# A change to a kernel

A Trainium2 kernel in raw Bass. Each change is traced through the code before it is run; then its result is given, and at the end why.

## The inputs

From the reference program:

~~~python
D_MODEL = 1024
BATCH = 1
SEQ = 512
DEPTH = 2
DEC_BATCH = 8
DEC_SEQ = 8
PAST_LEN = 512
PAGE_SIZE = 128
N_MIXERS = 2
N_FOX_LAYERS = (DEPTH + 1) // 2
N_MLSTM_LAYERS = DEPTH // 2
FOX_HEADS = 16
FOX_HEAD_DIM = D_MODEL // FOX_HEADS
FOX_Q_BLOCK = 128
FOX_IN = 3 * D_MODEL + FOX_HEADS
MLSTM_HEADS = 8
MLSTM_DV = D_MODEL // MLSTM_HEADS
MLSTM_DK = MLSTM_DV // 2
MLSTM_CHUNK = 64
MLSTM_IN = 2 * MLSTM_HEADS * MLSTM_DK + 2 * D_MODEL + 2 * MLSTM_HEADS
MOE_GROUPS = 4
MOE_EXPERTS_PER_GROUP = 8
MOE_EXPERTS = MOE_GROUPS * MOE_EXPERTS_PER_GROUP
MOE_TOP_K = 2
MOE_HIDDEN = 256
RMS_EPS = 1e-6
F32 = jnp.float32
kernel_name = 'hybrid_fox_mlstm_hmoe_step'
~~~

The reference program's inputs, by name, type and shape:

~~~text
x_prompt: float32 [1, 512, 1024]
x_sample: float32 [8, 8, 1024]
cache_k: float32 [1, 40, 128, 16, 64]
cache_v: float32 [1, 40, 128, 16, 64]
cache_logf: float32 [1, 40, 128, 16]
page_table: int32 [8, 4]
state_C: float32 [1, 8, 8, 64, 128]
state_n: float32 [1, 8, 8, 64]
state_m: float32 [1, 8, 8]
norm_mix: float32 [2, 1024]
norm_ffn: float32 [2, 1024]
norm_final: float32 [1024]
fox_w_in: float32 [1, 1024, 3088]
fox_b_f: float32 [1, 16]
fox_w_out: float32 [1, 1024, 1024]
mlstm_w_in: float32 [1, 1024, 3088]
mlstm_b_i: float32 [1, 8]
mlstm_b_f: float32 [1, 8]
mlstm_head_norm: float32 [1, 8, 128]
mlstm_w_out: float32 [1, 1024, 1024]
moe_w_group: float32 [2, 1024, 4]
moe_b_group: float32 [2, 4]
moe_w_router: float32 [2, 1024, 32]
moe_b_router: float32 [2, 32]
moe_w_gate: float32 [2, 32, 1024, 256]
moe_w_up: float32 [2, 32, 1024, 256]
moe_w_down: float32 [2, 32, 256, 1024]
~~~

## The kernel

This version passes the check below. Parts that the changes do not touch are left out, as marked.

~~~python
from contextlib import ExitStack
import numpy as np
import concourse.bass as bass
from concourse import mybir
F32 = mybir.dt.float32
I32 = mybir.dt.int32
U32 = mybir.dt.uint32
ALU = mybir.AluOpType
ACT = mybir.ActivationFunctionType
AX = mybir.AxisListType.X
P = 128
D = 1024
KC = D // P
PROMPT, SB, SS = 512, 8, 8
SAMP = SB * SS
NT = PROMPT // P + 1
TOK = PROMPT + SAMP
ROWS = [P] * (NT - 1) + [SAMP]
FH, FD = 16, 64
PAIRS = FH // 2
# ... lines 21 to 37 left out
CONSTS = [("ident", P), ("fold4", FH), ("neg_causal", P), ("neg_causal_t", P), ("before", P), ("ones", PAST + SS),
# ... lines 39 to 47 left out
FOX = [("qT", PAIRS * TOK), ("kT", PAIRS * TOK), ("v", NT * D), ("kpg", NPAGE * D), ("vpg", NPAGE * D),
       ("dbias", 2 * (PAST + SAMP)), ("qbd", SB * PAIRS * 32), ("kS", PAIRS * SAMP), ("negS", SAMP),
       ("sc", 6 * PROMPT), ("spread", PROMPT), ("tri", 4 * TRI[NT - 1])]
# ... lines 51 to 54 left out
def constants():
    c = {n: np.zeros((P, w), np.float32) for n, w in CONSTS}
    i, r = np.arange(P)[:, None], np.arange(P)[None, :]
    c["ident"][:] = i == r
# ... lines 59 to 79 left out
    c["fold"][:] = i % SLOT == np.arange(LG)[None, :]
    return np.concatenate([c[n] for n, _ in CONSTS], 1)
class Chain:
    def __init__(self, eng, sem, base=0):
        self.eng, self.sem, self.base, self.n = eng, sem, base, 0
    def step(self, ins):
        self.n += 1
        return ins.then_inc(self.sem, 1)
    def wait(self):
        self.eng.wait_ge(self.sem, self.base + self.n)
    def __call__(self, ins):
        self.step(ins)
        self.wait()
def trunk(nc, i, o):
    with ExitStack() as ctx:
        def lasting(name):
            return ctx.enter_context(nc.semaphore(name))
        phases = []
        sets = [[lasting(f"set{n}_{k}") for k in range(SET)] for n in range(2)]
        taken = []
        def sem(name):
            while len(taken) <= len(phases):
                taken.append([])
            taken[len(phases)].append(name)
            return sets[len(phases) % 2][len(taken[len(phases)]) - 1]
        def sb(name, shape, dt=F32, where=ctx):
            return where.enter_context(nc.sbuf_tensor(name, shape, dt))
        ps = ctx.enter_context(nc.psum_tensor("ps", [P, 8, 512], F32))
        psf = ps[:].rearrange("p b n -> p (b n)")
# ... lines 109 to 114 stand in the diff
        cst = sb("cst", [P, CW])
        x = sb("x", [P, NT, D])
        rows = sb("rows", [P, NT, D])
        turned = sb("turned", [P, KC, TOK])
        gains = sb("gains", [P, 4, KC])
        sq = sb("sq", [P, NT])
        ms = sb("ms", [P, NT])
        rstd = sb("rstd", [P, NT])
        half = sb("half", [P, 1])
        small_m = sb("small_m", [MH, 2 + SB])
        bi, bf_m, m0T = small_m[:, 0:1], small_m[:, 1:2], small_m[:, 2:2 + SB]
        share = [sb(f"share{j}", [P, NT]) for j in range(2)]
        def const(name, p=P):
            at, w = OFFSET[name]
            return cst[0:p, at:at + w]
        ident = const("ident")
        passed = lasting("passed")
        def alone(eng):
            eng.sem_inc(passed, 1)
        back_in = [[lasting(f"back_in{layer}_{n}") for n in range(NT)] for layer in range(2)]
        out_in, x_again = [lasting(f"out_in{c}") for c in range(KC)], lasting("x_again")
        W0_AT = 2 * 8 * D - SB * NPAGE
        back = []
        gl_in, last_gain = lasting("gl_in"), []
        BEGUN = ((0, 1), (0, 2))
        def project_tile(pe, layer, w, n, chunks):
            for c in chunks:
                pe.wait_ge(out_in[c], 16 * (layer + 1))
                for half in range(2):
                    pe.matmul(ps[:, 2 * n + half, :], turned[:, c, n * P:(n + 1) * P], w[:, c, half * 512:half * 512 + 512],
                              start=(c == 0), stop=False)
        def idle_products(pe, count, bank):
            for _ in range(count):
                pe.matmul(ps[:, bank, :], ident, const("ones")[:, 0:512], start=True, stop=True)
# ... lines 149 to 165 left out
        def fox():
# ... lines 167 to 172 left out
            qT = part("qT").rearrange("p (c t) -> p c t", c=PAIRS)
            kT = part("kT").rearrange("p (c t) -> p c t", c=PAIRS)
# ... lines 175 to 188 left out
        def fox_project(pages, arena, qT, kT, v, tri):
# ... lines 190 to 218 left out
            halves = turned[:].rearrange("p c (u t) -> p c u t", u=2)
# ... lines 220 to 276 left out
            def load_gain(eng, layer, k, landed):
                g = i["norm_ffn" if k else "norm_mix"]
                eng.dma_start(gains[:, 2 * layer + k, :], g[layer, :].rearrange("(p c) -> p c", c=KC)).then_inc(landed, 16)
# ... lines 280 to 355 left out
            def weight_sums(eng, ch, unit, before_third=None):
                B, (T1, T2, T4) = operands(unit)
                pieces = [slice(0, KH)] if before_third is None else [slice(c, c + 1) for c in range(KH)]
                for out, left, right in ((T1, B[0][1], B[0][0]), (T2, B[1][1], T1), (T4, B[1][0], T2), (B[0][1], B[1][1], B[0][1])):
                    if out is T2 or out is T4:
                        ch.wait()
                    if out is B[0][1] and before_third is not None:
                        eng.wait_ge(before_third, 1)
                    for c in pieces:
                        ch.step(eng.tensor_tensor(out[:, c], left[:, c], right[:, c], ALU.subtract))
                ch.wait()
            def keys(pe, g):
# ... lines 368 to 370 left out
                for c in range(KC):
                    for half in range(2):
                        mm = pe.matmul(ps[:, 2 * (g % 3) + half, 0:HT], wblk[:, g // 4, c, (g % 4) * P:(g % 4 + 1) * P],
                                       turned[:, c, half * HT:(half + 1) * HT], start=(c == 0), stop=(c == KC - 1))
                mm.then_inc(k_done, 1)
            def flip(pe, at):
# ... lines 377 to 381 left out
                for c in range(KC):
                    mm = pe.transpose(ps2[:, 1 + at % 3, c * P:c * P + r], rows[0:r, n, c:D:KC], ident[0:r, 0:r])
                mm.then_inc(flipped, 1)
            def gates_half(pe, half):
                for c in range(KC):
                    g = c % GTILES
                    mm = pe.matmul(ps[g * GW:(g + 1) * GW, 6 + half, 0:HT], wf[:, c, :], turned[:, c, half * HT:(half + 1) * HT],
# ... lines 389 to 397 left out
            def first_half(pe, half):
                for c in range(KC):
                    mm = pe.matmul(ps[:, half, 0:HT], wblk[:, 0, c, 0:P], turned[:, c, half * HT:(half + 1) * HT],
# ... lines 401 to 403 left out
            def turn_past(pe, b):
                if b >= 2:
                    pe.wait_ge(past_kept, b - 1)
                for g in range(NPAGE):
                    mm = pe.transpose(ps[0:FH, 6 + b % 2, g * P:(g + 1) * P], lf_pages[:, b * NPAGE + g, :], ident)
                mm.then_inc(past_turned, 1)
            def turn_keys(pe, n):
# ... lines 411 to 413 left out
                for p in range(PAIRS):
                    mm = pe.transpose(ps2[0:r, 2 + n % 2, p * P:(p + 1) * P], kT[:, p, n * P:n * P + r], ident)
# ... lines 416 to 427 left out
            def pe_(pe):
                pe.wait_ge(ident_in, 16)
                for _ in range(9):
                    pe.matmul(ps[:, 0, 0:P], ident, ident, start=True, stop=True)
# ... lines 432 to 446 left out
                for unit in range(K_UNITS):
# ... lines 448 to 459 left out
                    if unit == 0:
                        pe.wait_ge(lf_ready, 1)
                        for n, r in enumerate(ROWS):
                            mm = pe.transpose(ps[0:r, 6, n * FH:(n + 1) * FH], lf[:, n * P:n * P + r], ident[0:FH, 0:FH])
# ... lines 464 to 527 left out
            def scale_of(unit):
                return FD ** -0.5 if unit >= K_UNITS + V_UNITS else 1.0
            def unit_copies(act, unit):
                x_bank, y_bank, _ = banks(unit)
                wide = 512 if unit in (K_UNITS, K_UNITS + 1) else HT
                for k, (dst, bank) in enumerate(zip(kept_parts(unit), (x_bank, y_bank, x_bank))):
# ... lines 534 to 536 left out
                    act.activation(dst, ps[:, bank, 0:wide], ACT.Copy, scale=scale_of(unit)).then_inc(copied, 1)
                act.wait_ge(product, 7 * unit + 7)
                for dst, cols in places(unit, 1, 0):
                    ins = act.activation(dst, ps[:, x_bank, cols], ACT.Copy, scale=scale_of(unit))
# ... lines 541 to 550 left out
            def keep_sample_values(act):
                act.wait_ge(sv_done, 1)
                for blk in range(2):
                    act.activation(v[0:SAMP, L, blk * 512:blk * 512 + 512], ps[blk * SAMP:(blk + 1) * SAMP, 2 + blk, :], ACT.Copy
                                   ).then_inc(v_kept, 1)
            def act_(act):
# ... lines 557 to 566 left out
                for g in range(2):
                    act.wait_ge(k_done, g + 1)
                    act.activation(kT[:, g, 0:PROMPT].rearrange("d (h t) -> d h t", h=2), ps[:, 2 * g:2 * g + 2, 0:HP], ACT.Copy)
                    act.activation(kT[:, g, PROMPT:TOK].rearrange("d (h t) -> d h t", h=2), ps[:, 2 * g:2 * g + 2, HP:HT], ACT.Copy
# ... lines 571 to 657 left out
                    unit_sum(dve, 2, k)
                dve.memset(v[SAMP:P, L, :], 0.0)
                dve.wait_ge(negs_out, 32)
                dve.wait_ge(negc_out, 16)
                keep_keys(0)
                keep_keys(1)
                unit_sum(dve, K_UNITS, 0)
                keep_keys(2)
                unit_sum(dve, K_UNITS, 1)
                keep_keys(3)
                unit_sum(dve, K_UNITS, 2)
                keep_keys(4)
                for unit in range(K_UNITS + 1, K_UNITS + V_UNITS + Q_UNITS):
                    for k in range(3):
                        unit_sum(dve, unit, k)
            phases.append(dict(sp=sp_, pool=pool_, pe=pe_, act=act_, dve=dve_))
        def load_page(sp, cache, dst, pages, b, g, landed):
            page = sp.value_load(pages[0:1, NPAGE * b + g:NPAGE * b + g + 1], min_val=0, max_val=cache.shape[1] - 1)
            sp.dma_start(dst[:, g, :], cache[0, bass.ds(page, 1)].rearrange("a p h d -> p (a h d)")).then_inc(landed, 16)
        def fox_attention(part, qT, kT, v, pages, w0):
            QT_ = NT - 1
            STEPS = PAIRS * QT_
            W = PAST + SAMP
            tri = part("tri").rearrange("p (u h k) -> p u h k", u=2, h=2)
            spread = part("spread")
            sc = part("sc").rearrange("p (u k) -> p u k", u=6)
            flat = rows[:].rearrange("p n d -> p (n d)")
            pT = flat[:, 0:2 * QT_ * PROMPT].rearrange("p (h k q) -> p h k q", h=2, k=QT_)
            pa = ExitStack()
# ... lines 687 to 692 stand in the diff
            kpg = [part("kpg").rearrange("p (g n) -> p g n", g=NPAGE), x[:, 0:NPAGE, :],
                   part("qT", NPAGE * D).rearrange("p (g n) -> p g n", g=NPAGE)]
            vpg = [t.rearrange("p (g n) -> p g n", g=NPAGE)
                   for t in (part("vpg"), part("kT", NPAGE * D), part("sc", NPAGE * D))]
            RING = len(kpg)
            dbias = part("dbias").rearrange("p (u k) -> p u k", u=2)
            qbd = part("qbd").rearrange("p (b h c) -> p b h c", b=SB, h=PAIRS)
            kS = part("kS").rearrange("p (h t) -> p h t", h=PAIRS)
            negS = part("negS")
            KT_ = flat[:, 0:PAIRS * PAST].rearrange("p (c t) -> p c t", c=PAIRS)
            later = part("tri")[:, 6 * PROMPT:]
            pr = later[:, 0:2 * W].rearrange("p (u k) -> p u k", u=2)
            prT = later[:, 2 * W:2 * W + (NPAGE + 1) * P].rearrange("p (g q) -> p g q", q=P)
            d_o = later[:, 2 * W + (NPAGE + 1) * P:2 * W + (NPAGE + 1) * P + 4 * FD]
            tri_in = [[sem(f"tri_in{u}_{t}") for t in range(QT_)] for u in range(2)]
            masked, s_done, m_done = sem("pa_masked"), sem("pa_s_done"), sem("pa_m_done")
# ... lines 709 to 714 stand in the diff
            kt_done, kt_kept = sem("dkt_done"), [sem("dkt_kept_a"), sem("dkt_kept_v")]
            ds_done, dtopped, dp_ready = sem("ds_done"), sem("d_topped"), sem("dp_ready")
            db_ready = sem("db_ready")
            dt_done, dt_kept, dts_kept, zero_d = sem("dt_done"), sem("dt_kept"), sem("dts_kept"), sem("d_zero")
            do_done, dinverted, do_kept, dot_done, dot_kept = (sem("do_done"), sem("d_inverted"), sem("do_kept"),
                                                               sem("dot_done"), sem("dot_kept"))
            PREP = 6
            def sp_(sp):
                def pair_rows(p):
                    for t in range(QT_):
                        if p >= 2:
                            sp.wait_ge(m_done, 2 * (QT_ * (p - 2) + t + 1))
                        tri_rows(sp, tri, p, t, tri_in[p % 2][t])
                def past_rows(b):
                    if b >= 2:
# ... lines 730 to 735 stand in the diff
                    pair_rows(p)
                    if p - 2 < NPAGE:
                        load_page(sp, i["cache_k"], kpg[0], pages, 0, p - 2, k_in[0])
                    else:
# ... lines 740 to 751 stand in the diff
                        keys_in(b + 1)
                    past_rows(b)
                def w_chunk(c):
                    sp.dma_start(w0[:, c, :], i["fox_w_out"][0][c * P:(c + 1) * P, :]).then_inc(out_in[c], 16)
                sp.wait_ge(kt_done, PAIRS * (SB - 1))
                w_chunk(0)
                w_chunk(1)
                sp.wait_ge(do_done, SB - 1)
                for c in range(2, 6):
                    w_chunk(c)
                sp.wait_ge(dtopped, SB)
                w_chunk(6)
                w_chunk(7)
                sp.wait_ge(kt_done, PAIRS * SB)
                for n in range(NT - 1):
                    sp.dma_start(x[:, n, :], i["x_prompt"][0, n * P:(n + 1) * P, :]).then_inc(x_again, 16)
                sp.dma_start(x[0:SAMP, NT - 1, :], i["x_sample"].rearrange("b s d -> (b s) d")).then_inc(x_again, 16)
            def pool_(pool):
                def masks(p):
                    for t in range(QT_):
                        pool.wait_ge(tri_in[p % 2][t], 16 * ((p + 1) // 2))
                        mask_rows(pool, tri, p, t, masked)
                masks(1)
                for p in range(2, PAIRS):
                    masks(p)
                    if p - 2 < NPAGE:
                        load_page(pool, i["cache_v"], vpg[0], pages, 0, p - 2, v_in[0])
                pool.wait_ge(masked, QT_ * (PAIRS - 1))
                ch = Chain(pool, dec_own)
                ch(pool.memset(qbd, 0.0))
                for h in range(2):
                    r = slice(h * FD, (h + 1) * FD)
                    for j in range(2):
                        at = 16 * j + 8 * h
                        ch(pool.tensor_copy(qbd[r, :, j:PAIRS:2, at:at + SS].rearrange("d b g s -> d g b s"),
                                            qT[r, j:PAIRS:2, PROMPT:TOK].rearrange("d g (b s) -> d g b s", s=SS)))
# ... lines 788 to 791 left out
                    for g in range(NPAGE):
                        load_page(pool, i["cache_v"], vpg[b % RING], pages, b, g, v_in[b % RING])
                for b in range(SB):
                    if b >= 2:
                        pool.wait_ge(dtopped, b - 1)
                    pool.tensor_tensor(dbias[:, b % 2, PAST:].rearrange("p (c s) -> p c s", s=SS),
                                       const("dec_mask")[:, b * SAMP:(b + 1) * SAMP].rearrange("p (c s) -> p c s", s=SS),
                                       negS[:, b * SS:(b + 1) * SS].unsqueeze(1).broadcast_to([P, SB, SS]), ALU.add
                                       ).then_inc(db_ready, 1)
                    if b == 1:
                        pool.wait_ge(s_done, STEPS)
                        values_in(1)
                        pool.wait_ge(o_kept, PAIRS)
                        values_in(2)
                    if b >= 2 and b + 1 < SB:
                        pool.wait_ge(do_done, b - 1)
                        values_in(b + 1)
            def scores(pe, s):
                p, t = divmod(s, QT_)
                if s >= 2:
                    pe.wait_ge(m_done, 2 * (s - 1))
                for h in range(2):
                    r = slice(h * FD, (h + 1) * FD)
                    mm = pe.matmul(ps[:, 2 * (s % 2) + h, 0:(t + 1) * P], qT[r, p, t * P:(t + 1) * P], kT[r, p, 0:(t + 1) * P],
                                   start=True, stop=True)
                mm.then_inc(s_done, 1)
            def turn_weights(pe, s):
                t = s % QT_
                for h in range(2):
# ... lines 821 to 826 stand in the diff
            def values(pe, p, k):
# ... lines 828 to 847 stand in the diff
                    if n >= 4:
                        pe.wait_ge(kt_kept[p % 2], (n - 4) // 2 + 1)
                    for g in range(NPAGE):
                        mm = pe.transpose(ps[:, p % 4, g * P:(g + 1) * P], kpg[b % RING][:, g, p * P:(p + 1) * P], ident)
                    mm.then_inc(kt_done, 1)
            def d_turn_weights(pe, b):
                pe.wait_ge(dp_ready, b + 1)
                if b:
                    pe.wait_ge(dot_kept, 2 * b)
                else:
                    pe.wait_ge(o_kept, PAIRS)
                for g in range(NPAGE):
                    pe.transpose(ps[:, 6, g * P:(g + 1) * P], pr[:, b % 2, g * P:(g + 1) * P], ident)
                pe.transpose(ps[0:SAMP, 7, 0:P], pr[:, b % 2, PAST:W], ident).then_inc(dt_done, 1)
            def d_values(pe, b):
                pe.wait_ge(dt_kept, b + 1)
                pe.wait_ge(dts_kept, b + 1)
                pe.wait_ge(v_in[b % RING], 64 * (b // RING + 1))
                if b:
                    pe.wait_ge(do_kept, b)
                for k in range(NPAGE + 1):
                    for g in range(4):
                        src = vpg[b % RING][:, k, :] if k < NPAGE else v[:, NT - 1, :]
                        mm = pe.matmul(ps[32 * g:32 * g + 32, 7, P:P + 4 * FD], prT[:, k, 32 * g:32 * g + 32],
                                       src[:, 4 * FD * g:4 * FD * (g + 1)], start=(k == 0), stop=(k == NPAGE))
                mm.then_inc(do_done, 1)
            def d_scores(pe, b):
                for u in range(2):
                    pe.wait_ge(kt_kept[u], 4 * b + 4)
                if b:
                    pe.wait_ge(dtopped, b)
                else:
# ... lines 880 to 885 stand in the diff
                            p = 2 * g + j
                            mm = pe.matmul(ps[32 * g:32 * g + 32, bank, 0:keys.shape[2]], qbd[:, b, p, :], keys[:, p, :],
                                           start=(j == 0), stop=(j == 1))
                mm.then_inc(ds_done, 1)
            def begin(pe, c):
                for n in BEGUN[0]:
                    project_tile(pe, 0, w0, n, [c])
            def d_turn_out(pe, b):
                pe.wait_ge(do_kept, b + 1)
                for t in range(2):
                    mm = pe.transpose(ps[:, 6, t * P:(1 + t) * P], d_o[:, t * P:(t + 1) * P], ident)
                mm.then_inc(dot_done, 1)
            def pe_(pe):
                scores(pe, 0)
                for s in range(STEPS + 2):
                    if s + 1 < STEPS:
                        scores(pe, s + 1)
                    if s == STEPS + 1:
                        pe.wait_ge(m_done, 2 * STEPS)
                        pe.wait_ge(k_in[0], 64)
                        d_turn_keys(pe, 0, range(0, 4))
# ... lines 907 to 920 stand in the diff
                        turn_weights(pe, s - 1)
                for b in range(SB + 1):
                    if 0 < b < SB:
                        pe.wait_ge(k_in[b % RING], 64 * (b // RING + 1))
                        d_turn_keys(pe, b, range(0, 4))
                    if b:
                        d_turn_weights(pe, b - 1)
                    if b == SB:
                        begin(pe, 1)
                    if b < SB:
                        d_turn_keys(pe, b, range(4, PAIRS))
                    if b:
                        d_values(pe, b - 1)
                    if b < SB:
                        d_scores(pe, b)
                    if b == SB - 1:
                        begin(pe, 0)
                    elif b == SB:
                        begin(pe, 2)
                    if b:
                        d_turn_out(pe, b - 1)
                begin(pe, 3)
            def keep_turned(eng, s, h):
                p, t = divmod(s, QT_)
                eng.wait_ge(t_done, 2 * s + h + 1)
                if p:
                    eng.wait_ge(pv_done, QT_ * (p - 1) + t + 1)
                dst = pT[:, h, 0:t + 1, t * P:(t + 1) * P]
                src = ps[:, 4 + h, 0:(t + 1) * P].rearrange("p (k q) -> p k q", q=P)
                if h:
                    eng.tensor_copy(dst, src).then_inc(t_kept[1], 1)
                else:
                    eng.activation(dst, src, ACT.Copy).then_inc(t_kept[0], 1)
            def act_(act):
                def soft(s):
                    t = s % QT_
                    for h in range(2):
                        n = 2 * s + h
# ... lines 959 to 977 stand in the diff
                        if b:
                            act.wait_ge(ds_done, b)
                        else:
                            act.wait_ge(pv_done, QT_ * PAIRS)
                    act.activation(KT_[:, p, :], ps[:, p % 4, :], ACT.Copy).then_inc(kt_kept[0], 1)
                def d_soft(b):
                    act.wait_ge(dtopped, b + 1)
                    act.activation(pr[:, b % 2, :], pr[:, b % 2, :], ACT.Exp, bias=dnegtop[:, b:b + 1], scale=-1.0,
                                   accum_out=dtotal[:, b:b + 1]).then_inc(dp_ready, 1)
                def d_keep_weights(b):
                    act.wait_ge(dt_done, b + 1)
                    if b:
                        act.wait_ge(do_done, b)
                    act.activation(prT[:, 0:NPAGE, :], ps[:, 6, :].rearrange("p (g q) -> p g q", q=P), ACT.Copy
                                   ).then_inc(dt_kept, 1)
                for b in range(SB + 1):
                    if b < SB:
                        d_keep_keys(b, 0)
                    if b:
                        d_soft(b - 1)
                    if b < SB:
                        d_keep_keys(b, 2)
                        d_keep_keys(b, 4)
                    if b:
                        d_keep_weights(b - 1)
                    if b < SB:
                        d_keep_keys(b, 6)
            def dve_(dve):
                def maximum(s):
                    p, t = divmod(s, QT_)
                    w = (t + 1) * P
                    if p:
                        dve.wait_ge(masked, QT_ * (p - 1) + t + 1)
                    dve.wait_ge(s_done, s + 1)
                    for h in range(2):
                        n = 2 * s + h
                        if n >= 6:
                            dve.wait_ge(t_done, n - 5)
                        dve.tensor_tensor_reduce(sc[:, n % 6, 0:w], ps[:, 2 * (s % 2) + h, 0:w], tri[:, (p + 1) % 2, h, TRI[t]:TRI[t] + w],
                                                 -1.0, -NEG, ALU.add, ALU.min, negm[:, n:n + 1]).then_inc(m_done, 1)
                def invert(p):
                    n = 2 * QT_ * p
# ... lines 1020 to 1028 stand in the diff
                    if 2 <= s < STEPS + 2:
                        keep_turned(dve, s - 2, 1)
                    if s >= 5 and s % QT_ == 1:
                        invert((s - 5) // QT_)
                    if s < STEPS:
                        maximum(s)
                output(PAIRS - 1)
                dve.memset(prT[SAMP:P, NPAGE, :], 0.0).then_inc(zero_d, 1)
                dve.wait_ge(zero_d, 1)
                def d_keep_keys(b, p):
                    dve.wait_ge(kt_done, PAIRS * b + p + 1)
                    if b and p == 1:
                        dve.wait_ge(ds_done, b)
                    elif p == 1:
                        dve.wait_ge(pv_done, QT_ * PAIRS)
                    dve.tensor_copy(KT_[:, p, :], ps[:, p % 4, :]).then_inc(kt_kept[1], 1)
                def d_maximum(b):
                    dve.wait_ge(ds_done, b + 1)
                    dve.wait_ge(db_ready, b + 1)
                    dve.wait_ge(db_in[b % 2], 16 * (b // 2 + 1))
                    if b >= 2:
                        dve.wait_ge(dt_done, b - 1)
                    dve.tensor_tensor_reduce(pr[:, b % 2, :], psf[:, 4 * 512:4 * 512 + W], dbias[:, b % 2, :], -1.0, -NEG,
                                             ALU.add, ALU.min, dnegtop[:, b:b + 1]).then_inc(dtopped, 1)
                def d_invert(b):
                    dve.wait_ge(dp_ready, b + 1)
                    dve.reciprocal(drinv[:, b:b + 1], dtotal[:, b:b + 1]).then_inc(dinverted, 1)
                def d_keep_new_weights(b):
                    dve.wait_ge(dt_done, b + 1)
                    if b:
                        dve.wait_ge(do_done, b)
                    dve.tensor_copy(prT[0:SAMP, NPAGE, :], ps[0:SAMP, 7, 0:P]).then_inc(dts_kept, 1)
                def d_keep_out(b):
                    dve.wait_ge(do_done, b + 1)
                    dve.wait_ge(dinverted, b + 1)
                    if b:
                        dve.wait_ge(dot_done, b)
                    dve.tensor_scalar(d_o, ps[:, 7, P:P + 4 * FD], drinv[:, b:b + 1], None, ALU.mult).then_inc(do_kept, 1)
                def d_place(b):
                    dve.wait_ge(dot_done, b + 1)
                    for h in range(2):
                        r = slice(h * FD, (h + 1) * FD)
                        src = ps[r, 6, SS * h:SS * h + SS]
                        src = bass.AP(src.tensor, src.offset, [src.ap[0], [32, 4], [P + 16, 2], [1, SS]])
                        dve.tensor_copy(turned[r, :, PROMPT + b * SS:PROMPT + (b + 1) * SS].rearrange("d (g t) q -> d g t q", t=2),
# ... lines 1074 to 1094 left out
            pa.close()
        def out_and_experts(layer, w):
# ... lines 1097 to 1105 left out
            spare = turned[:].rearrange("p c t -> p (c t)")
# ... lines 1107 to 1117 left out
            both = sb(tag + "both", [P, NT + 1, EXP], where=mx)
# ... lines 1119 to 1142 left out
            both_ready, rank_done, sel_ready, src_done = sem(tag + "both"), sem(tag + "rank"), sem(tag + "sel"), sem(tag + "src")
# ... lines 1144 to 1156 left out
            def used(eng):
                eng.wait_ge(index_ready, 3)
                return eng.value_load(ctl[0:1, MORE:MORE + 1], min_val=0, max_val=MORE)
# ... lines 1160 to 1270 left out
            def multiply_out(pe):
                for c in range(KC):
                    pe.wait_ge(out_in[c], 16 * (layer + 1))
                    for n in range(L):
                        if n in BEGUN[layer] and c < KC // 2:
                            continue
                        for half in range(2):
                            mm = pe.matmul(ps[:, 2 * n + half, :], turned[:, c, n * P:(n + 1) * P],
# ... lines 1279 to 1282 left out
                for c in range(KC):
                    for half in range(2):
                        mm = pe.matmul(ps[half * SAMP:(half + 1) * SAMP, half, :], turned[:, c, PROMPT:TOK],
                                       w[:, c, half * 512:half * 512 + 512], start=(c == 0), stop=(c == KC - 1))
                mm.then_inc(multiplied, 1)
            def flip(pe, n):
# ... lines 1289 to 1296 left out
                for c in range(KC):
                    mm = pe.transpose(ps2[:, (1, 2, 1, 2, 0)[n], c * P:c * P + r], rows[0:r, n, c:D:KC], ident[0:r, 0:r])
                mm.then_inc(flipped, 1)
            def logits(pe, n):
                r = ROWS[n]
                pe.wait_ge(gained, n + 1)
                for c in range(KC):
                    half = c % 2
                    mm = pe.matmul(psf[half * SLOT:(half + 1) * SLOT, 6 * 512 + n * P:6 * 512 + n * P + r], wr[:, c, :],
                                   turned[:, c, n * P:n * P + r], start=(c < 2), stop=(c >= KC - 2))
# ... lines 1307 to 1332 left out
            def turn_rows(pe, p, s):
                for c in range(KC):
                    mm = pe.transpose(psf[:, c * P:(c + 1) * P], xg[:, s, c:D:KC], ident)
# ... lines 1336 to 1347 left out
            def turn_hidden(pe, p):
                for m in range(2):
                    mm = pe.transpose(ps[:, 4, m * P:(m + 1) * P], hid[:, m:HID:2], ident)
# ... lines 1351 to 1427 left out
            def scale(act, n):
                r = ROWS[n]
                act.wait_ge(rooted, n + 1)
                act.activation(rows[0:r, n, :], x[0:r, n, :], ACT.Copy, scale=rstd[0:r, n:n + 1]).then_inc(scaled, 1)
# ... lines 1432 to 1434 left out
            def keep_hidden(act, p):
                act.wait_ge(at_done, p + 1)
                act.activation(aT[p % 2], ps[:, 4, 0:2 * P].rearrange("p (m t) -> p m t", t=P), ACT.Copy).then_inc(at_kept, 1)
            def keep_rows_act(act, p, s):
                act.wait_ge(y_done, p + 1)
                act.activation(y[:, s, 0:512], ps[:, 5, :], ACT.Copy).then_inc(y_kept_a, 1)
# ... lines 1441 to 1475 left out
            def keep_gained(dve, n):
                r = ROWS[n]
                dve.wait_ge(flipped, n + 1)
                dve.tensor_tensor(turned[:, :, n * P:n * P + r],
# ... lines 1480 to 1640 left out
        def mlstm_project(qT, kT, knat, vaug, og, nat, carryb, C, qs, ws, tri01, negg_dram, small, zone):
# ... lines 1642 to 1668 left out
            v_done, v_kept, o_done, o_kept = sem("mv_done"), sem("mv_kept"), sem("mo_done"), sem("mo_kept")
# ... lines 1670 to 1736 left out
            def narrow(pe, g, k, bank, done):
                for c in range(KC):
                    for half in range(2):
                        mm = pe.matmul(ps[:, bank + half, 0:HT], wblk[k % 3][:, c, g * P:(g + 1) * P],
                                       turned[:, c, half * HT:(half + 1) * HT], start=(c == 0), stop=(c == KC - 1))
                mm.then_inc(done, 1)
            def turn_keys(pe, n):
# ... lines 1744 to 1746 left out
                for p in range(MPAIRS):
                    mm = pe.transpose(ps[0:r, 6 + n % 2, p * P:(p + 1) * P], kT[:, p, n * P:n * P + r], ident)
                mm.then_inc(kn_done, 1)
            def turn_gates(pe):
                pe.wait_ge(exped, 1)
                pe.wait_ge(kn_kept, NT)
                for n, r in enumerate(ROWS):
                    for k, src in enumerate((a, enm, wk)):
                        pe.transpose(ps[0:r, 6, (n * 4 + k) * MH:(n * 4 + k + 1) * MH], src[:, n * P:n * P + r], ident[0:MH, 0:MH])
                pe.transpose(ps[0:SAMP, 6, ((NT - 1) * 4 + 3) * MH:NT * 4 * MH], wint, ident[0:MH, 0:MH])
# ... lines 1757 to 1762 left out
                pe.transpose(ps[:, 7, 32:32 + SB * MPAIRS], nT, ident[0:SB * MPAIRS, 0:SB * MPAIRS]).then_inc(nat_done, 1)
# ... lines 1764 to 1771 left out
            def wide(pe, first, done, kept):
                for m in range(2 * L):
# ... lines 1774 to 1779 left out
                    for c in range(KC):
                        mm = pe.matmul(ps[:, m % 4, :], turned[:, c, n * P:(n + 1) * P], wblk[k % 3][:, c, :],
# ... lines 1782 to 1789 left out
                for c in range(KC):
                    for blk in range(2):
                        mm = pe.matmul(ps[blk * SAMP:(blk + 1) * SAMP, 4 + blk, :], turned[:, c, PROMPT:TOK],
                                       wblk[(first + blk) % 3][:, c, :], start=(c == 0), stop=(c == KC - 1))
                mm.then_inc(done, 1)
            def gates_half(pe, half):
                for c in range(KC):
                    g = c % GTILES
                    mm = pe.matmul(ps[g * GW:(g + 1) * GW, 6 + half, 0:HT], wg[:, c, :], turned[:, c, half * HT:(half + 1) * HT],
# ... lines 1799 to 1808 left out
            def first_half(pe, half, chunks):
                for c in chunks:
                    mm = pe.matmul(ps[:, 4 + half, 0:HT], wblk[0][:, c, 0:P], turned[:, c, half * HT:(half + 1) * HT],
# ... lines 1812 to 1814 left out
            def flip(pe, n):
# ... lines 1816 to 1819 left out
                for c in range(KC):
                    mm = pe.transpose(ps2[:, n % 2, c * P:c * P + r], rows[0:r, n, c:D:KC], ident[0:r, 0:r])
                mm.then_inc(flipped, 1)
            def pe_(pe):
# ... lines 1824 to 1853 left out
                wide(pe, 4, o_done, o_kept)
            def act_(act):
# ... lines 1856 to 1864 left out
                for g in range(4):
                    act.wait_ge(k_done, g + 1)
                    bank = 2 * ((g + 2) % 3)
                    act.activation(kT[:, g, :].rearrange("d (h t) -> d h t", h=2), ps[:, bank:bank + 2, 0:HT], ACT.Copy
# ... lines 1869 to 1871 left out
                for g in range(4):
                    act.wait_ge(q_done, g + 1)
                    bank = 2 * ((g + 6) % 3)
                    act.activation(qT[:, g, :].rearrange("d (h t) -> d h t", h=2), ps[:, bank:bank + 2, 0:HT], ACT.Copy,
                                   scale=MK ** -0.5).then_inc(q_kept, 1)
                for n, r in enumerate(ROWS):
                    act.wait_ge(kn_done, n + 1)
                    act.activation(knat[0:r, n, :], ps[0:r, 6 + n % 2, :], ACT.Copy).then_inc(kn_kept, 1)
                for m in range(2 * L):
                    blk, n = divmod(m, L)
                    act.wait_ge(o_done, m + 1)
                    act.activation(og[:, n, blk * 512:blk * 512 + 512], ps[:, m % 4, :], ACT.Sigmoid).then_inc(o_kept, 1)
# ... lines 1884 to 1887 left out
                for blk in range(2):
                    act.activation(og[0:SAMP, L, blk * 512:blk * 512 + 512], ps[blk * SAMP:(blk + 1) * SAMP, 4 + blk, :], ACT.Sigmoid
                                   ).then_inc(o_kept, 1)
            def scale(act, n):
                r = ROWS[n]
                act.wait_ge(rooted, n + 1)
                act.activation(rows[0:r, n, :], x[0:r, n, :], ACT.Copy, scale=rstd[0:r, n:n + 1]).then_inc(scaled, 1)
            def dve_(dve):
# ... lines 1896 to 1900 left out
                def keep(n):
                    r = ROWS[n]
                    dve.wait_ge(flipped, n + 1)
                    dve.tensor_tensor(turned[:, :, n * P:n * P + r], ps2[:, n % 2, :].rearrange("p (c t) -> p c t", t=P)[:, :, 0:r],
# ... lines 1905 to 1983 left out
                for k in range(2 * L):
                    blk, n = divmod(k, L)
                    dve.wait_ge(o_kept, k + 1)
# ... lines 1987 to 1994 left out
                for blk in range(2):
                    dve.wait_ge(o_kept, 2 * L + blk + 1)
# ... lines 1997 to 2000 left out
        def mlstm():
# ... lines 2002 to 2017 left out
            negg_dram = nc.dram_tensor("negg_rows", (MH, TOK), F32, kind="Internal").ap()
# ... lines 2019 to 2031 left out
        def mlstm_cells(qT, kT, knat, vaug, og, nat, carryb, C, qs, ws, tri01, negg_dram, zone, w1):
# ... lines 2033 to 2207 left out
            def flip(pe, p):
# ... lines 2209 to 2214 left out
                for h in range(2):
                    for t in range(KT):
                        mm = pe.transpose(ps[:, 2 + h, t * P:(t + 1) * P], rows_[:, t, h, :], ident)
                mm.then_inc(f_done, 1)
            def flip_samples(pe):
                pe.wait_ge(sst_ready, 1)
                pe.wait_ge(w_ready, PER_PAIR + 4)
                for h in range(MH):
                    mm = pe.transpose(ps[:, 2, h * SAMP:(h + 1) * SAMP], staged[R, 1, h * MV:(h + 1) * MV], ident[R, R])
# ... lines 2224 to 2244 left out
            def pe_(pe):
# ... lines 2246 to 2264 left out
                pe.transpose(ps[0:NN, 7, 0:P], nn[:], ident).then_inc(nn_turned, 1)
# ... lines 2266 to 2300 left out
            def keep_flipped(act, p):
                act.wait_ge(f_done, p + 1)
                act.activation(turned[:, 2 * p:2 * p + 2, 0:PROMPT], ps[:, 2:4, :], ACT.Copy).then_inc(f_kept, 1)
            def act_(act):
                exps(act, 0, range(KT))
                act.wait_ge(cp_done, 1)
                for u in range(2):
                    ins = act.activation(cp[:, 2 * u:2 * u + 2, :], ps[:, 6 + u, :].rearrange("p (c v) -> p c v", v=256)[:, :, 0:A], ACT.Copy)
# ... lines 2309 to 2315 left out
                act.activation(n_rows[:], ps[0:NN, 7, 0:P], ACT.Copy).then_inc(nn_kept, 1)
                for p in range(1, MPAIRS + 1):
# ... lines 2318 to 2323 left out
                    if p == 1:
                        act.wait_ge(sf_done, 1)
                        act.activation(turned[:, :, PROMPT:TOK], ps[:, 2, :].rearrange("p (h t) -> p h t", t=SAMP), ACT.Copy
# ... lines 2327 to 2459 left out
        def run(eng, who):
            for n, phase in enumerate(phases):
                if who == phase.get("clears", "pool") and n:
                    for s in sets[(n - 1) % 2][0:len(taken[n - 1])]:
                        eng.sem_clear(s)
                if who in phase:
                    phase[who](eng)
                eng.drain().then_inc(together, 1)
                if who == "sp" and "late" in phase:
                    phase["late"](eng)
                eng.wait_ge(together, 5 * (n + 1))
                alone(eng)
# ... lines 2472 to 2486 left out
OUTS = [("y_prompt", (1, PROMPT, D)), ("y_sample", (SB, SS, D)),
        ("k_prompt", (1, 1, PROMPT, FH, FD)), ("v_prompt", (1, 1, PROMPT, FH, FD)), ("logf_prompt", (1, 1, PROMPT, FH)),
        ("k_sample", (1, SB, SS, FH, FD)), ("v_sample", (1, SB, SS, FH, FD)), ("logf_sample", (1, SB, SS, FH)),
        ("C_prompt", (1, 1, MH, MK, MV)), ("n_prompt", (1, 1, MH, MK)), ("m_prompt", (1, 1, MH)),
        ("C_sample", (1, SB, MH, MK, MV)), ("n_sample", (1, SB, MH, MK)), ("m_sample", (1, SB, MH))]
def kernel(**inputs):
# ... lines 2493 to 2496 left out
    for name, a in dict(inputs, consts=constants()).items():
        a = np.ascontiguousarray(a)
        arrays["in_" + name] = a
        ins[name] = nc.dram_tensor("in_" + name, a.shape, mybir.dt.from_np(a.dtype), kind="ExternalInput").ap()
    for name, shape in OUTS:
        outs[name] = nc.dram_tensor("out_" + name, shape, F32, kind="ExternalOutput").ap()
# ... lines 2503 to 2505 left out
~~~

## The check

Each version is built for the chip and then run in the instruction-level simulator with its race detector on. The run must end, and the outputs must be finite and agree with the reference within bounds. A version can fail by a data race, a semaphore race, a deadlock, NaN or inf, wrong values, a read of memory that it has not written, or a refusal by the build. The simulator fills memory that was never written with NaN and refuses most reads of bytes that still belong to an earlier tile. The race detector takes semaphore waits and drains, with what follows from them, as order. Queue order serves between TensorE's matmuls and transposes, except in the row-tile case below; on another engine it does not order a compute instruction's write after an earlier compute instruction's read, whatever the distance. It also counts as data races, when nothing orders them, two engines on one PSUM bank and 32-partition quadrant, reads included; two matmuls from different row tiles of one tiling mode into one bank and quadrant; and two Pool instructions in which different Q7 cores both read or both write the same 16 partitions, the cores being counted from each operand's start partition. A wait on an engine's compute instruction covers its earlier compute instructions. Most reads of SBUF or PSUM bytes last written under another tensor's name are refused, padding included.

## Change 1, to the kernel above

~~~diff
--- before.py
+++ after.py
@@ -109,6 +109,7 @@
         ps2 = ps[:].rearrange("p (c b) n -> p c (b n)", b=2)
         h_dram = [nc.dram_tensor(f"h_rows{n}", (TOK, D), F32, kind="Internal").ap() for n in range(2)]
         y_dram = nc.dram_tensor("expert_rows", (2 * TOK, D), F32, kind="Internal").ap()
+        rinv_dram = nc.dram_tensor("rinv_rows", (PAIRS, 2 * (NT - 1), P), F32, kind="Internal").ap()
         negc_dram = nc.dram_tensor("negc_rows", (FH, PROMPT), F32, kind="Internal").ap()
         negs_dram = nc.dram_tensor("negs_rows", (FH, SB, PAST), F32, kind="Internal").ap()
         negs_new_dram = nc.dram_tensor("negs_new_rows", (FH, SB * SS), F32, kind="Internal").ap()
@@ -687,6 +688,7 @@
             negm = sb("pa_negmax", [P, 2 * STEPS], where=pa)
             rsum = sb("pa_sum", [P, 2 * STEPS], where=pa)
             rinv = sb("pa_inv", [P, 2 * STEPS], where=pa)
+            rb_rows = sb("pa_rb", [2 * QT_, P], where=pa)
             dnegtop = sb("dnegtop", [P, SB], where=pa)
             dtotal = sb("dtotal", [P, SB], where=pa)
             drinv = sb("drinv", [P, SB], where=pa)
@@ -709,6 +711,7 @@
             p_ready, t_done, t_kept = sem("pa_p_ready"), sem("pa_t_done"), [sem("pa_t_kept_a"), sem("pa_t_kept_v")]
             inverted, pv_done, rb_done, rb_kept, o_kept = (sem("pa_inverted"), sem("pa_pv_done"), sem("pa_rb_done"),
                                                             sem("pa_rb_kept"), sem("pa_o_kept"))
+            rb_out, rb_in = sem("pa_rb_out"), sem("pa_rb_in")
             dec_in, dec_own = sem("dec_in"), sem("dec_own")
             k_in, v_in = [sem(f"dk_in{u}") for u in range(RING)], [lasting(f"dv_in{u}") for u in range(RING)]
             db_in = [sem("db_in0"), sem("db_in1")]
@@ -730,6 +733,16 @@
                         sp.wait_ge(dtopped, b - 1)
                     sp.dma_start(dbias[:, b % 2, 0:PAST], negs_dram[:, b, :].unsqueeze(1).broadcast_to([FH, SS, PAST])
                                  ).then_inc(db_in[b % 2], 16)
+                def spread_rows(p):
+                    sp.wait_ge(rb_kept, p + 1)
+                    sp.dma_start(rinv_dram[p], rb_rows[:]).then_inc(rb_out, 16)
+                    sp.wait_ge(rb_out, 16 * (p + 1))
+                    if p:
+                        sp.wait_ge(o_kept, p)
+                    for h in range(2):
+                        sp.dma_start(spread[h * FD:(h + 1) * FD, :].rearrange("d (t q) -> d t q", q=P),
+                                     rinv_dram[p].rearrange("(t h) q -> h t q", h=2)[h:h + 1].broadcast_to([FD, QT_, P])
+                                     ).then_inc(rb_in, 16)
                 pair_rows(1)
                 sp.dma_start(negS, negs_new_dram.unsqueeze(1).broadcast_to([FH, SS, SB * SS])).then_inc(dec_in, 16)
                 for p in range(2, PAIRS):
@@ -740,12 +753,15 @@
                         past_rows(p - 2 - NPAGE)
                     if p >= PAIRS - NPAGE:
                         load_page(sp, i["cache_k"], kpg[1], pages, 1, p - PAIRS + NPAGE, k_in[1])
+                    spread_rows(p - 2)
+                spread_rows(PAIRS - 2)
                 def keys_in(b):
                     for g in range(NPAGE):
                         load_page(sp, i["cache_k"], kpg[b % RING], pages, b, g, k_in[b % RING])
                 sp.wait_ge(s_done, STEPS)
                 sp.wait_ge(dec_own, PREP)
                 keys_in(2)
+                spread_rows(PAIRS - 1)
                 for b in range(2, SB):
                     if b + 1 < SB:
                         sp.wait_ge(kt_done, PAIRS * (b - 1))
@@ -821,6 +837,8 @@
                     pe.wait_ge(p_ready, 2 * s + h + 1)
                     if s:
                         pe.wait_ge(t_kept[h], s)
+                    if t == QT_ - 1 and s > QT_:
+                        pe.wait_ge(rb_kept, s // QT_)
                     for k in range(t + 1):
                         mm = pe.transpose(ps[:, 4 + h, k * P:(k + 1) * P], sc[:, (2 * s + h) % 6, k * P:(k + 1) * P], ident)
                     mm.then_inc(t_done, 1)
@@ -828,20 +846,17 @@
                 if k == 0:
                     for h in range(2):
                         pe.wait_ge(t_kept[h], QT_ * (p + 1))
-                    if p:
-                        pe.wait_ge(o_kept, p)
+                    if p >= 2:
+                        pe.wait_ge(o_kept, p - 1)
                 for h in range(2):
-                    mm = pe.matmul(ps[h * FD:(h + 1) * FD, 6, k * P:PROMPT], v[:, k, (2 * p + h) * FD:(2 * p + h + 1) * FD],
+                    mm = pe.matmul(ps[h * FD:(h + 1) * FD, 6 + p % 2, k * P:PROMPT], v[:, k, (2 * p + h) * FD:(2 * p + h + 1) * FD],
                                    pT[:, h, k, k * P:PROMPT], start=(k == 0), stop=(k == QT_ - 1))
                 mm.then_inc(pv_done, 1)
-            def spread_sums(pe, p):
+            def turn_sums(pe, p):
                 pe.wait_ge(inverted, p + 1)
-                for t in range(QT_):
-                    for h in range(2):
-                        n = 2 * (QT_ * p + t) + h
-                        mm = pe.matmul(ps[h * FD:(h + 1) * FD, 7, t * P:(t + 1) * P], rinv[:, n:n + 1].broadcast_to([P, FD]),
-                                       ident, start=True, stop=True)
-                mm.then_inc(rb_done, 1)
+                if p == PAIRS - 1:
+                    pe.wait_ge(t_kept[0], STEPS)
+                pe.transpose(ps[0:2 * QT_, 4, 3 * P:4 * P], rinv[:, 2 * QT_ * p:2 * QT_ * (p + 1)], ident).then_inc(rb_done, 1)
             def d_turn_keys(pe, b, pairs):
                 for p in pairs:
                     n = PAIRS * b + p
@@ -880,6 +895,7 @@
                     pe.wait_ge(dec_own, PREP)
                     for h in range(2):
                         pe.wait_ge(t_kept[h], STEPS)
+                    pe.wait_ge(rb_kept, PAIRS)
                 for bank, keys in ((4, KT_), (5, kS)):
                     for j in range(2):
                         for g in range(4):
@@ -907,14 +923,14 @@
                     if s == STEPS + 1:
                         for k in range(QT_):
                             values(pe, PAIRS - 1, k)
-                        spread_sums(pe, PAIRS - 1)
+                        turn_sums(pe, PAIRS - 1)
                     elif s >= 5:
                         p, k = divmod(s - 5, QT_)
                         if k == 0:
                             turn_weights(pe, s - 1)
                         values(pe, p, k)
-                        if k == 2:
-                            spread_sums(pe, p)
+                        if k == 0:
+                            turn_sums(pe, p)
                         if k:
                             turn_weights(pe, s - 1)
                     elif s:
@@ -959,19 +975,18 @@
                         act.wait_ge(m_done, n + 1)
                         act.activation(sc[:, n % 6, 0:(t + 1) * P], sc[:, n % 6, 0:(t + 1) * P], ACT.Exp, bias=negm[:, n:n + 1],
                                        scale=-1.0, accum_out=rsum[:, n:n + 1]).then_inc(p_ready, 1)
-                def keep_spread(p):
+                def keep_sums(p):
                     act.wait_ge(rb_done, p + 1)
                     if p:
-                        act.wait_ge(o_kept, p)
-                    act.activation(spread, ps[:, 7, :], ACT.Copy).then_inc(rb_kept, 1)
+                        act.wait_ge(rb_out, 16 * p)
+                    act.activation(rb_rows[:], ps[0:2 * QT_, 4, 3 * P:4 * P], ACT.Copy).then_inc(rb_kept, 1)
                 for s in range(STEPS + 3):
                     if 2 <= s < STEPS + 2:
                         keep_turned(act, s - 2, 0)
-                    if s >= 8 and s % QT_ == 0:
-                        keep_spread((s - 8) // QT_)
+                    if s >= 6 and s % QT_ == 2:
+                        keep_sums((s - 6) // QT_)
                     if s < STEPS:
                         soft(s)
-                keep_spread(PAIRS - 1)
                 def d_keep_keys(b, p):
                     act.wait_ge(kt_done, PAIRS * b + p + 1)
                     if p == 0:
@@ -1020,9 +1035,9 @@
                     dve.wait_ge(p_ready, n + 2 * QT_)
                     dve.reciprocal(rinv[:, n:n + 2 * QT_], rsum[:, n:n + 2 * QT_]).then_inc(inverted, 1)
                 def output(p):
-                    dve.wait_ge(rb_kept, p + 1)
+                    dve.wait_ge(rb_in, 32 * (p + 1))
                     dve.wait_ge(pv_done, QT_ * (p + 1))
-                    dve.tensor_tensor(turned[:, p, 0:PROMPT], ps[:, 6, :], spread, ALU.mult).then_inc(o_kept, 1)
+                    dve.tensor_tensor(turned[:, p, 0:PROMPT], ps[:, 6 + p % 2, :], spread, ALU.mult).then_inc(o_kept, 1)
                 for s in range(STEPS + 3):
                     if s >= 9 and s % QT_ == 1:
                         output((s - 9) // QT_)
~~~

### Trace

1. The diff, in order.
 - `rinv_dram`: DRAM [8, 8, 128].
 - `rb_rows`: SBUF [8, 128], 512 bytes per partition.
 - `rb_out`, `rb_in`: two new semaphores.
 - `spread_rows(p)` on SP: `rb_rows` to `rinv_dram[p]`, then two broadcast loads into the halves of `spread`. It is called for pairs 0 to 7.
 - `turn_weights`: a new wait on `rb_kept` when t is 3 and s is above 4.
 - `values`: bank 6 becomes bank `6 + p % 2`; its wait becomes `o_kept >= p - 1`.
 - `spread_sums` (matmuls into bank 7) becomes `turn_sums`: one transpose into `ps[0:8, 4, 384:512]`.
 - `d_scores`, b = 0: a new wait `rb_kept >= PAIRS`.
 - PE loop: the call moves from k == 2 to k == 0.
 - ACT: `keep_spread` becomes `keep_sums`, reading bank 4 into `rb_rows`, at trips s = 6, 10, ..., 34.
 - DVE: `output` waits on `rb_in` and reads bank `6 + p % 2`.

2. Shapes and legality. QT_ = 4, STEPS = 32. `rinv[:, 8p:8p+8]` is [128, 8], so its transpose is [8, 128] float32, which fits columns 384 to 511 of bank 4. ACT reads PSUM and writes SBUF at partitions 0 to 7. The DMA `rb_rows` to `rinv_dram[p]` is 8 by 128 on both sides. Row order is n = 2t + h, and `"(t h) q -> h t q"` with h = 2 picks that order. `spread[64h:64h+64]` viewed as d, t, q is 64 by 4 by 128, matching the broadcast. No fault in shape. Growth is half a KiB per partition, so no sum is formed. The size of SET is in a line left out, so the two extra semaphores cannot be counted.

3. The DRAM and SBUF chain. Write of `rb_rows`: `keep_sums(p)`, after `rb_out >= 16p`, so the earlier store has read it. Store: after `rb_kept >= p + 1`. Load: after `rb_out >= 16(p+1)`, the full count of the only DMA on that semaphore. `spread` is overwritten after `o_kept >= p`, when `output(p-1)` has read it. `output(p)` waits `rb_in >= 32(p+1)`. Could two DMAs on `rb_in` meet an early wait? Pair p+1's loads are issued only after `o_kept >= p + 1`, which follows the wait for pair p, so the count 32(p+1) needs both loads in full. The Trainium skill warns that intermediate counts say nothing; no intermediate count is used. Closed.

4. Deadlock. First trips: `output(0)` at DVE trip 9 needs `spread_rows(0)`, reached on SP after `pair_rows(2)`, which needs `m_done >= 8`, from `maximum(3)`. `rb_kept >= 1` comes at ACT trip 6, which needs `rb_done` from PE trip 5. `pair_rows(3)` now stands behind it, and its rows are first read by `maximum(12)`, after `output(0)`. A middle trip: `spread_rows(3)` needs `rb_kept >= 4` (ACT trip 18) and `o_kept >= 3` (`output(2)`, DVE trip 17). Last: `turn_sums(7)` at PE trip 33 waits `t_kept[0] >= 32`, given at ACT trip 33; `keep_sums(7)` is at ACT trip 34, within `range(35)`. `spread_rows(7)` follows `keys_in(2)`, whose `dec_own` comes from Pool work that does not need `output(7)` in the printed lines. The wait in `turn_weights(7)`, `rb_kept >= 1`, is at PE trip 8, while ACT trip 6 has no need of it. No cycle is seen.

5. Banks 6 and 7. `values(p, 0)` with p = 2 writes bank 6 after `o_kept >= 1`, so `output(0)` has read it. With p = 3 bank 7 needs `o_kept >= 2`, so `output(1)` has read it. `output(p)` waits `pv_done >= 4(p+1)`, so values of that pair are complete, and the other pair uses the other bank. The decode use of 6 and 7 starts after `o_kept >= PAIRS` in `d_turn_weights(0)`. Closed.

6. Bank 4 and `turn_sums`: does something order the new write against ACT reading the same bank? Take p = 0, PE trip s = 5, k = 0. The PE order is `scores(6)`, `turn_weights(4)`, `values(0, 0)`, `turn_sums(0)`. `turn_weights(4)` writes `ps[:, 4, 0:128]` and `ps[:, 5, 0:128]`. ACT then runs `keep_turned(act, 4, 0)`, reading `ps[:, 4, 0:128]` over all 128 partitions. It waits `t_done >= 9` and, with its own p = 1 and t = 0, `pv_done >= 1`. `values(0, 0)` gives that 1. So this read becomes free to start exactly when the instruction just before `turn_sums(0)` completes.

7. What `turn_sums(0)` waits for: `inverted >= 1`, and `t_kept[0]` only `if p == PAIRS - 1`. `invert(0)` at DVE trip 5 follows `p_ready >= 8` (softs through step 3) and `keep_turned(3, 1)`. Earlier PE waits in this trip are `m_done >= 10`, `p_ready >= 10`, `t_kept[h] >= 4` in `turn_weights(4)` and again in `values(0, 0)`. The fourth `t_kept[0]` is `keep_turned(3, 0)`. The read for step 4 is the fifth. Nothing waits for five before `turn_sums(0)`.
 In the other direction, ACT at trip 6 performs `keep_turned(4, 0)` first and only then `keep_sums(0)`, whose `rb_done >= 1` is too late to order the earlier read. Thus a PE write of partitions 0 to 7 of bank 4 and an ACT read of partitions 0 to 31 of bank 4 have no order either way.

8. Do the disjoint columns, 384 to 511 against 0 to 127, save it? The Trainium skill's PSUM page states that two engines on one bank and 32-partition quadrant collide even at disjoint columns, and the check counts this as a data race. They share quadrant 0. The suspicion stands.

9. Does it recur, and does the read side have the same gap? For p = 3, PE trip 17, `turn_sums(3)` has `t_kept[0] >= 16`, while `keep_turned(16, 0)` is the seventeenth; `output(2)` through `inverted` reaches back only to `rb_kept >= 3`, ACT trip 14. For p = 7 the special wait closes it.
 Next, `keep_sums(0)` reads bank 4 after `keep_turned(4, 0)`. PE trip 6 runs `turn_weights(5)`, t = 1, which waits `p_ready >= 11` and `t_kept[0] >= 5`. The `rb_kept` wait applies only at t = 3. So PE can write `ps[:, 4, 0:256]` while ACT reads `ps[0:8, 4, 384:512]`: a second unordered pair in bank 4, quadrant 0. The decode tail is guarded by `rb_kept >= PAIRS` before `d_scores(0)` writes bank 4.

10. Weighing. The data path and counts hold, and no deadlock appears. The new use of bank 4 protects its columns (t = 3 alone), but not the bank. The earliest fault is `turn_sums(0)` against `keep_turned(4, 0)`; the second is `keep_sums(0)` against `turn_weights(5)`. Both lack order on every schedule, since no chain of waits joins them. The forecast is a data race, a PSUM bank conflict between TensorE and ScalarE on bank 4. The remaining doubt is the unseen semaphore set size, which could make the build refuse first.

Verdict before the run: it fails with a data race (chance of passing: 4 in 100).

### Result

The version failed with a data race.

~~~text
PsumBankConflict: PSUM bank conflict (core 0): Activation READ(ps) and the earlier PE WRITE(ps) both use PSUM bank 4, partitions 0-31, and nothing orders them: the earlier instruction is PE instruction #499 and engine Activation is only synchronized with PE instructions through #498.
Prior Instruction I-7597 :  PE Matmult wait:S[set1_15]>=1 out=[dt.float32@ps_set+2432:[[4096, 8], [1, 128]]] in=[dt.float32@cst_set:[[2385, 128], [1, 128]], dt.float32@pa_inv_set:[[64, 128], [1, 8]]] start_tensor_calc=True stop_tensor_calc=True is_transpose=True tile_size=(128, 32) tile_position=(0, 0)  update:S[set1_17]++1
Current Instruction I-2287 : ACT Activation wait:S[set1_16]>=1 out=[dt.float32@rows_set:[[5120, 128], [1, 128]]] in=[dt.float32@ps_set+2048:[[4096, 128], [1, 128]], 0, 1, 0] func=ActivationFunctionType.Copy  update:S[set1_13]++1
~~~

## Trying a fix

Steps 6 and 7 found this: PE #499, `ps_set+2432`, is `turn_sums(0)`; the Activation READ at 2048 is `keep_turned(4, 0)`, synchronized through #498. Step 9's second pair, `keep_sums(p)` against `turn_weights(4p + 5)`, needs closing too. Each PE write needs ACT's preceding bank-4 read finished.

~~~diff
--- before.py
+++ after.py
@@ -838,5 +838,5 @@
                     if s:
                         pe.wait_ge(t_kept[h], s)
-                    if t == QT_ - 1 and s > QT_:
+                    if t == 1 and s > QT_:
                         pe.wait_ge(rb_kept, s // QT_)
                     for k in range(t + 1):
@@ -855,6 +855,5 @@
             def turn_sums(pe, p):
                 pe.wait_ge(inverted, p + 1)
-                if p == PAIRS - 1:
-                    pe.wait_ge(t_kept[0], STEPS)
+                pe.wait_ge(t_kept[0], min(QT_ * (p + 1) + 1, STEPS))
                 pe.transpose(ps[0:2 * QT_, 4, 3 * P:4 * P], rinv[:, 2 * QT_ * p:2 * QT_ * (p + 1)], ident).then_inc(rb_done, 1)
             def d_turn_keys(pe, b, pairs):
~~~

`turn_sums(p)` now waits for all earlier bank-4 copies, and `turn_weights(4p + 5)` waits for `rb_kept >= p + 1`, so both pairs are ordered. The new risk is deadlock: ACT trip 4p + 6 needs `values(p, 0)`, already issued, and `maximum(4p + 5)`, which needs no later PE work; `keep_sums(p)` precedes `soft(4p + 6)`. The old t = 3 wait is subsumed. A fault hidden in left-out lines remains possible, but passing is likely. Chance of passing: 87 in 100.

The patched version passed the check.

The run confirms that both unordered pairs on bank 4 are closed and that no deadlock or wrong value follows. It does not prove the `rb_kept` hunk alone, since no run tested the hunks apart, and the patched version was not run on a chip. The patch cures the fault. It gives up an overlap for pairs 0 to 6: TensorE now holds `turn_sums(p)` until `keep_turned(4p + 4, 0)` has read bank 4, and `turn_weights(4p + 5)` until `keep_sums(p)` has. Pair 7 had its waits already.

## Why change 1 failed

The rule comes from the check and from the Trainium skill's PSUM page: two engines on one bank and 32-partition quadrant need an order, even at disjoint columns.

In the kernel before, `spread_sums` wrote bank 7, and `turn_weights` alone wrote bank 4 at this stage, guarded by `t_kept[h]`. A run on a chip could go wrong too: the page reports a collision error and mostly wrong data for overlapping accesses.

The trace in hindsight. The forecast was right, and steps 6 to 8 decided it. Step 4's "first read by `maximum(12)`" rests on the left-out body of `mask_rows`, which Pool runs on those rows earlier. Step 6's "exactly when" is too strong: the read's own waits are met then, but in ACT's queue it also stands behind `soft(5)`, which waits for `maximum(5)`. The missing order is the same. Step 2's open doubt about the semaphore count is settled: the program built and ran. Step 9's second pair, `keep_sums(0)` against `turn_weights(5)`, was not reported by a run. By the waits it was real, and the patched version orders it by moving the `rb_kept` wait from t = 3 to t = 1.

To carry over. When a change puts a new TensorE write into free columns of a PSUM bank that another engine still reads, check that waits order the write, one way or the other, against every access by another engine to that bank and quadrant, and do the same for any new read that comes with it.
